# A change to a kernel

A Trainium2 kernel in raw Bass. Each change is traced through the code before it is run; then its result is given, and at the end why.

## The inputs

From the reference program:

~~~python
D_MODEL = 2048
BATCH = 1
SEQ = 256
DEPTH = 1
GRID_W = 64
NA_HEADS = 8
NA_HEAD_DIM = 128
NA_WIDTH = NA_HEADS * NA_HEAD_DIM
NA_MAX_ROWS = 8
NA_COLS = 16
S5_GROUP = 16
S5_GROUPS = 64
S5_WIDTH = S5_GROUP * S5_GROUPS
S5_STATE = 64
D_FF = 256 * (-(-8 * D_MODEL // (3 * 256)))
IN_COLS = 3 * NA_WIDTH + S5_WIDTH + 2 * D_MODEL
LN_EPS = 1e-5
DEEPNORM_ALPHA = (2.0 * DEPTH) ** 0.25
DEEPNORM_BETA = (8.0 * DEPTH) ** -0.25
kernel_name = "hybrid_natten_s5_gated_deepnorm"
_drawn_inputs = setup_inputs
def setup_inputs(seed: int = 0) -> dict:
    key = jax.random.key(seed)
    ks = jax.random.split(key, 32)
    f32 = jnp.float32
    L = DEPTH
    nrm = lambda k, shape, sc: jax.random.normal(k, shape, f32) * sc
    n = jnp.arange(S5_STATE, dtype=f32)
    return {
        "x": nrm(ks[0], (BATCH, SEQ, D_MODEL), 1.0),
        "w_in": nrm(ks[1], (L, D_MODEL, IN_COLS), D_MODEL ** -0.5),
        "b_gate": nrm(ks[2], (L, 2 * D_MODEL), 0.02),
        "na_rpb": nrm(ks[3], (L, NA_HEADS, 2 * NA_MAX_ROWS - 1, 2 * NA_COLS - 1), 0.1),
        "w_na_out": nrm(ks[4], (L, NA_WIDTH, D_MODEL), NA_WIDTH ** -0.5),
        "s5_a_re": -0.5 + nrm(ks[5], (L, 2, S5_GROUPS, S5_STATE), 0.01),
        "s5_a_im": math.pi * n + nrm(ks[6], (L, 2, S5_GROUPS, S5_STATE), 0.01),
        "s5_log_dt": jax.random.uniform(ks[7], (L, 2, S5_GROUPS), f32, math.log(1e-3), math.log(1e-1)),
        "s5_b_re": nrm(ks[8], (L, 2, S5_GROUPS, S5_STATE, S5_GROUP), (2 * S5_GROUP) ** -0.5),
        "s5_b_im": nrm(ks[9], (L, 2, S5_GROUPS, S5_STATE, S5_GROUP), (2 * S5_GROUP) ** -0.5),
        "s5_c_re": nrm(ks[10], (L, 2, S5_GROUPS, S5_GROUP, S5_STATE), (2 * S5_STATE) ** -0.5),
        "s5_c_im": nrm(ks[11], (L, 2, S5_GROUPS, S5_GROUP, S5_STATE), (2 * S5_STATE) ** -0.5),
        "s5_d": nrm(ks[12], (L, S5_GROUPS, S5_GROUP), 1.0),
        "w_glu": nrm(ks[13], (L, S5_WIDTH, S5_WIDTH), S5_WIDTH ** -0.5),
        "b_glu": nrm(ks[14], (L, S5_WIDTH), 0.02),
        "w_s5_out": nrm(ks[15], (L, S5_WIDTH, D_MODEL), S5_WIDTH ** -0.5),
        "w_out": nrm(ks[16], (L, D_MODEL, D_MODEL), DEEPNORM_BETA * D_MODEL ** -0.5),
        "ln1_g": 1.0 + nrm(ks[17], (L, D_MODEL), 0.02),
        "ln1_b": nrm(ks[18], (L, D_MODEL), 0.02),
        "w_ffn_gate": nrm(ks[19], (L, D_MODEL, D_FF), D_MODEL ** -0.5),
        "w_ffn_up": nrm(ks[20], (L, D_MODEL, D_FF), D_MODEL ** -0.5),
        "w_ffn_down": nrm(ks[21], (L, D_FF, D_MODEL), DEEPNORM_BETA * D_FF ** -0.5),
        "ln2_g": 1.0 + nrm(ks[22], (L, D_MODEL), 0.02),
        "ln2_b": nrm(ks[23], (L, D_MODEL), 0.02),
    }
def setup_inputs(seed=0):
    import zlib
    import numpy as np
    out = dict(_drawn_inputs(seed))
    spreads = {}
    factors = {'b_gate': 52.792,
     'na_rpb': 8.0,
     's5_a_re': 64.0,
     's5_a_im': 60.592,
     's5_log_dt': 62.0,
     's5_b_re': 64.0,
     's5_b_im': 64.0,
     's5_c_re': 64.0,
     's5_c_im': 64.0,
     'b_glu': 56.612,
     'ln1_g': 2.712,
     'ln1_b': 2.726,
     'ln2_g': 8.015,
     'ln2_b': 8.153}
    for name, (base, spread) in spreads.items():
        noise = np.random.default_rng([zlib.crc32(name.encode()), seed]).standard_normal(out[name].shape)
        drawn = base * np.exp(spread * noise) if base else spread * noise
        out[name] = __import__('jax').numpy.asarray(drawn.astype(out[name].dtype))
    for name, factor in factors.items():
        out[name] = (out[name] * factor).astype(out[name].dtype)
    return out
~~~

## The kernel

This version passes the check below. Parts that the changes do not touch are left out, as marked.

~~~python
from contextlib import ExitStack
import numpy as np
import concourse.bass as bass
from concourse import mybir
F32 = mybir.dt.float32
F32R = mybir.dt.float32r
I32 = mybir.dt.int32
ALU = mybir.AluOpType
ACT = mybir.ActivationFunctionType
AX = mybir.AxisListType
P = 128
T = 256
TT = T // P
D = 2048
KD = D // P
HEADS = 8
DH = 128
GRID_W = 64
ROWS = T // GRID_W
# ... lines 20 to 27 left out
DFF = 5632
KF = DFF // P
# ... lines 30 to 32 left out
X_TO_W = {0: 0, 3: 1, 5: 2, 7: 3}
# ... lines 34 to 36 left out
HC = 1024
RAW = 4
SPL = 3
PER_F = 12
TILES = 8
Q = 4
NB = T // Q
# ... lines 44 to 46 left out
TOK = np.arange(T).reshape(NB, Q).T.reshape(-1)
# ... lines 48 to 54 left out
H_WO = H_S5O + KD
H_FF = H_WO + 4 * (KD // 2)
H_DN = H_FF + 4 * KF
# ... lines 58 to 62 left out
N_FF = N_WO + 8
N_DN = N_FF + 2 * KF
U_ORDER = [(0, 0), (1, 0), (2, 0), (0, 1), (1, 1), (2, 1)] + [(n, h) for n in range(3, KS) for h in range(2)]
# ... lines 66 to 78 left out
def build(nc, wstream, xT, xtok, bc_rows, params, bias, cols, lnrows, out):
    ctx = ExitStack()
    with ctx:
# ... lines 82 to 84 left out
        def sem(name):
            return ctx.enter_context(nc.semaphore(name))
        raw = at("raw", [P, RAW, HC], F32, 0)
        whi = at("whi", [P, SPL, HC], F32R, 16)
        wlo = at("wlo", [P, SPL, HC], F32R, 28)
        act16 = at("act16", [P, KD, 2, T], F32R, 40)
        ident = at("ident", [P, P], F32, 72)
        col = at("col", [P, 80], F32, 72.75)
# ... lines 93 to 125 left out
        S = at("S", [P, TT, T], F32, 216.25)
        PT = at("PT", [P, TT, T], F32, 218.25)
        sm = at("sm", [P, 4, TT], F32, 220.25)
        act8b = at("act8b", [P, KS, 2, T], F32R, 130)
        mid = at("mid", [P, KF, 2, T], F32R, 74)
        hp = at("hp", [P, TT, D], F32, 162)
# ... lines 132 to 134 left out
        hT = at("hT", [P, 2, 2, T], F32, 202)
# ... lines 136 to 138 left out
        ps = [ctx.enter_context(nc.psum_tensor(f"bank{i}", [P, 512], F32)) for i in range(8)]
        VB, YB, AB, WB = 3, 5, 6, 7
        u_dram = nc.dram_tensor("u_dram", [P, KS, T], F32, kind="Internal").ap()
        lag_dram = nc.dram_tensor("lag_dram", [P, 7 * 32], F32, kind="Internal").ap()
        v_dram = nc.dram_tensor("v_dram", [T, NW], F32, kind="Internal").ap()
        raw_landed = [sem(f"raw_landed{i}") for i in range(RAW)]
        hi_ready, lo_ready, w_used = sem("hi_ready"), sem("lo_ready"), sem("w_used")
# ... lines 146 to 151 stand in the diff
        zeroed = sem("zeroed")
        v_stored = [sem("v_stored0"), sem("v_stored1")]
        u_stored, u4_staged = sem("u_stored"), [sem("u4_staged0"), sem("u4_staged1")]
        bc_staged = [sem("bc_staged0"), sem("bc_staged1")]
        bp_prod, b_formed, b_spread = sem("bp_prod"), sem("b_formed"), sem("b_spread")
        c_prod, c_formed, c_spread, c0_ready = sem("c_prod"), sem("c_formed"), sem("c_spread"), sem("c0_ready")
        lags_kept, lags_stored, tb_staged = sem("lags_kept"), sem("lags_stored"), sem("tb_staged")
        w_round, w_evac = sem("w_round"), sem("w_evac")
        v_staged = [sem("v_staged0"), sem("v_staged1")]
        bias_staged = [sem("bias_staged0"), sem("bias_staged1")]
        v_ready, v_read = sem("v_ready"), sem("v_read")
        tab_prod, tab_ready, e_mirror, e_ready, r_ready = (sem(n) for n in ("tab_prod", "tab_ready", "e_mirror", "e_ready", "r_ready"))
        w_formed, z_scanned, p_formed, s_ready = (sem(n) for n in ("w_formed", "z_scanned", "p_formed", "s_ready"))
        y_done, fin_step = sem("y_done"), sem("fin_step")
        sc_ready, soft_step, exp_ready, sum_inv = sem("sc_ready"), sem("soft_step"), sem("exp_ready"), sem("sum_inv")
        p_ready, tr_ready, pt_ready, pv_done = sem("p_ready"), sem("tr_ready"), sem("pt_ready"), sem("pv_done")
        att_hi, att_lo = sem("att_hi"), sem("att_lo")
        gelu_done, ys_hi, ys_lo = sem("gelu_done"), sem("ys_hi"), sem("ys_lo")
        ga_sig, gs_sig, na_gated = sem("ga_sig"), sem("gs_sig"), sem("na_gated")
        glu_sig, glu_y, glu_hi, glu_lo = (sem(n) for n in ("glu_sig", "glu_y", "glu_hi", "glu_lo"))
        so_gated, mix_ready, mix_hi, mix_lo = sem("so_gated"), sem("mix_ready"), sem("mix_hi"), sem("mix_lo")
        xtok_landed, ln1_landed, ln2_landed = sem("xtok_landed"), sem("ln1_landed"), sem("ln2_landed")
        stat_ready, sqrt_loaded, var_ready, sd_ready, ln_step, norm_ready = (
            sem(n) for n in ("stat_ready", "sqrt_loaded", "var_ready", "sd_ready", "ln_step", "norm_ready"))
        hT_odd = sem("hT_odd")
        hT_psum, hT_f32, hT_hi, hT_lo, h_step = (sem(n) for n in ("hT_psum", "hT_f32", "hT_hi", "hT_lo", "h_step"))
        g_silu, mid_ready, mid_hi, mid_lo = (sem(n) for n in ("g_silu", "mid_ready", "mid_hi", "mid_lo"))
        loop_cross = sem("loop_cross")
        in_cross, x_cross, x_summed = sem("in_cross"), sem("x_cross"), sem("x_summed")
        g_cross, g_summed, u_cross, u_summed = (sem(n) for n in ("g_cross", "g_summed", "u_cross", "u_summed"))
        ln2_norm, ln2_gain, ln2_mul = sem("ln2_norm"), sem("ln2_gain"), sem("ln2_mul")
        ln2_dve, ln2_pool, stored = sem("ln2_dve"), sem("ln2_pool"), sem("stored")
        block = ctx.enter_context(nc.Block())
        def bank_of(n):
            if n < N_V:
                return n
            if n < N_LOOP:
                return (0, 1, 2, 5)[n - N_V]
            if n < N_NA1:
                return n % 3
            if n < N_WO:
                return (0, 1, 2, 3, 4, 7)[(n - N_NA1) % 6]
            if n < N_FF:
                return (5, 6, 4, 7, 0, 1, 2, 3)[n - N_WO]
            if n < N_DN:
                return (n - N_FF) % 6
            return (6 + n - N_DN) % 8
# ... lines 199 to 217 left out
        def _(sp):
            def load(m, c):
                if not (isinstance(m, int) and 12 * m + c < RAW):
                    sp.wait_ge(lo_ready, 12 * m + (c - RAW + 1))
                sp.dma_start(raw[:, c % RAW, :], wstream[bass.ds(12 * m + c, 1), :, :].rearrange("o p n -> p (o n)")
                             ).then_inc(raw_landed[c % RAW], 16)
            def stage_u(f):
                for j in range(Q):
                    sp.dma_start(u4[32 * j:32 * j + 32, f % 2, :, :], u_dram[:, f, NB * j:NB * j + NB]
                                 .rearrange("(q r) c -> r q c", r=32)).then_inc(u4_staged[f % 2], 16)
            def stage_bc(f):
                sp.dma_start(bcn[:, f % 2, :, :, :, :].rearrange("p b r t n -> p (b r t n)"), bc_rows[:, f, :]
                             ).then_inc(bc_staged[f % 2], 16)
            def stage_bias(f):
                sp.dma_start(bm[:, f % 2, :, :], bias[f, :, :].rearrange("p (t n) -> p t n", t=TT)
                             ).then_inc(bias_staged[f % 2], 16)
            def stage_v(f):
                sp.dma_start(vcur[:, f % 2, :, :], v_dram[:, DH * f:DH * f + DH].rearrange("(t p) n -> p t n", p=P)
                             ).then_inc(v_staged[f % 2], 16)
            def stage_tb(f):
                sp.wait_ge(lags_stored, 16 * f + 16)
                if f > 0:
                    sp.wait_ge(y_done, 2 * f - 1)
                for j in range(Q):
                    o = 32 * (Q - 1 - j)
                    sp.dma_start(tb[32 * j:32 * j + 32, :, :, :].rearrange("p q j n -> p q (j n)"),
# ... lines 244 to 250 stand in the diff
                load(0, c)
                if c in (4, 6):
                    stage_bc((c - 4) // 2)
                if c in (10, 12):
                    stage_bias((c - 10) // 2)
                if c == 27:
                    sp.wait_ge(u_stored, 16 * KS)
# ... lines 258 to 260 left out
            for f in range(HEADS):
                for j in range(PER_F):
                    if j == 7:
                        stage_tb(f)
                    if j == 4 and 1 <= f < KS - 1:
                        sp.wait_ge(y_done, 2 * f - 1)
                        stage_u(f + 1)
                    if j == 4 and f + 2 < KS:
                        sp.wait_ge(b_formed, 2 * f + 2)
                        sp.wait_ge(c_formed, 2 * f + 2)
                        sp.wait_ge(c0_ready, 2 * f + 2)
                        stage_bc(f + 2)
                    if j == 10 and 1 <= f < HEADS - 1:
                        sp.wait_ge(att_lo, f)
# ... lines 275 to 277 left out
            for c in range(H_NA1, H_S5O + KD):
                if c == H_S5O:
                    sp.wait_ge(ys_lo, 2)
                if c in (H_S5O, H_S5O + 2, H_S5O + 4, H_S5O + 6):
                    b = slice(256 * (c - H_S5O), 256 * (c - H_S5O) + 512)
                    sp.dma_start(hp[:, :, b], xtok[:, b].rearrange("(t p) n -> p t n", p=P)).then_inc(xtok_landed, 16)
                if c in (H_S5O + 8, H_S5O + 11):
                    n = (c - H_S5O - 8) // 3
                    sp.dma_start(lnrow[:, n, :], lnrows[n:n + 1, :].to_broadcast([P, D])).then_inc(ln1_landed, 16)
# ... lines 287 to 294 left out
            sp.wait_ge(h_step, 16)
            for r in range(2):
                sp.dma_start(lnrow[:, r, :], lnrows[2 + r:3 + r, :].to_broadcast([P, D])).then_inc(ln2_landed, 16)
# ... lines 298 to 302 left out
            for i in LN2_STORES:
                if i in LN2_DVE:
                    sp.wait_ge(ln2_dve, LN2_DVE.index(i) + 1)
                else:
                    sp.wait_ge(ln2_pool, LN2_POOL.index(i) + 1)
                t, b = i // 4, slice(i % 4 * 512, i % 4 * 512 + 512)
                sp.dma_start(out[t * P:(t + 1) * P, b], hp[:, t, b]).then_inc(stored, 16)
            sp.wait_ge(stored, 16 * len(LN2_STORES))
        @block.gpsimd
        def _(pool):
# ... lines 313 to 361 left out
            def form_b(f):
                wide = lambda v: v.rearrange("p (t n m) -> p t n m", n=Q, m=16)
                lo, hi = (pt[:, 2 * i:2 * i + 2, :].rearrange("p a n -> p (a n)") for i in range(2))
# ... lines 365 to 422 left out
        def _(act):
# ... lines 424 to 432 left out
            def spread_b(f):
# ... lines 434 to 438 left out
                for g in range(2):
                    h = slice(64 * g, 64 * g + 64)
                    act.activation(bp[h, :, :, :, 16 * g:16 * g + 16].rearrange("p r t j n -> p (r t j) n"),
                                   pt[h, :, :].rearrange("p a (m n) -> p (a m) n", n=16), ACT.Copy).then_inc(b_spread, 1)
# ... lines 443 to 453 left out
            def form_c0(f):
# ... lines 455 to 459 left out
                for g in range(2):
                    h = slice(64 * g, 64 * g + 64)
                    act.activation(cp[h, f % 2, :, :, 0, 16 * g:16 * g + 16].rearrange("p r t n -> p (r t) n"),
                                   bcn[h, f % 2, 1, :, :, :].rearrange("p r t n -> p (r t) n"), ACT.Copy).then_inc(c0_ready, 1)
            def decay_row(f):
# ... lines 465 to 469 left out
                act.activation(rr[:, :, 1:NB], r4[:, TILES * f:TILES * f + TILES].rearrange("p (t o) -> p t o", o=1)
                               .to_broadcast([P, TILES, NB - 1]), ACT.Copy).then_inc(r_ready, 1)
            def mirror(f):
                h = NB // 2
                act.wait_ge(tab_ready, 2 * f + 2)
                act.activation(ef[:, 0, :, 0:h], ef[:, 0, :, NB - 1:h - 1:-1], ACT.Copy).then_inc(e_mirror, 1)
                act.activation(ef[:, 2, :, 0:h], ef[:, 2, :, NB - 1:h - 1:-1], ACT.Copy, scale=-1.0).then_inc(e_mirror, 1)
                act.wait_ge(e_mirror, 2 * f + 2)
                act.activation(ef[:, 1::2, :, :].rearrange("p e t n -> p e (t n)"),
                               ef[:, 2:3, :, :].rearrange("p e t n -> p e (t n)").to_broadcast([P, 2, TILES * NB]), ACT.Copy,
                               scale=-1.0).then_inc(e_ready, 1)
            def keep_wb(f, g):
# ... lines 482 to 484 left out
                act.activation(wb[:, g % 2, 4 * (g // 2):4 * (g // 2) + 4, :].rearrange("p t n -> p (t n)"), ps[WB][:, :],
                               ACT.Copy).then_inc(w_evac, 1)
            def keep_lags(f):
                act.wait_ge(w_round, W_ROUNDS * f + 5)
                if f > 0:
                    act.wait_ge(lags_stored, 16 * f)
                act.activation(lags[:, :, :].rearrange("p m n -> p (m n)"), ps[WB][:, 0:224], ACT.Copy).then_inc(w_evac, 1)
                act.wait_ge(w_evac, W_ROUNDS * f + 5)
                if f > 0:
                    act.wait_ge(tb_staged, 64 * f)
                act.dma_start(lag_dram, lags[:, :, :].rearrange("p m n -> p (m n)")).then_inc(lags_stored, 16)
            def cross_in(t, c):
                act.wait_ge(w_used, c + 1)
                act.activation(u[:, t, :], ps[bank_of(N_U + t)][:, T:2 * T], ACT.Copy).then_inc(in_cross, 1)
            act.dma_start(scratch[:, 0:3, :], params).then_inc(par_landed, 16)
# ... lines 500 to 506 stand in the diff
                if c in U_EVAC:
                    cross_in(U_EVAC.index(c), c - LAG)
                if c - 2 in U_EVAC:
# ... lines 510 to 524 left out
                if c == 31:
                    keep_lags(0)
# ... lines 527 to 534 left out
            def softmax_norm(f):
                act.wait_ge(sum_inv, f + 1)
                for t in range(TT):
                    act.activation(S[:, t, :], S[:, t, :], ACT.Copy, scale=sm[:, 3, t:t + 1]).then_inc(p_ready, 1)
            def softmax_exp(f):
                act.wait_ge(soft_step, 3 * f + 3)
                for t in range(TT):
                    act.activation(S[:, t, :], S[:, t, :], ACT.Exp, bias=sm[:, 1, t:t + 1],
                                   accum_out=sm[:, 2, t:t + 1]).then_inc(exp_ready, 1)
            def pt_copy(f):
                act.wait_ge(tr_ready, f + 1)
                if f > 0:
                    act.wait_ge(pv_done, f)
                act.activation(PT[:, :, :].rearrange("p t n -> p (t n)"), ps[AB][:, :], ACT.Copy).then_inc(pt_ready, 1)
            def attn_hi(f):
                act.wait_ge(pv_done, f + 1)
                act.activation(act8a[:, f, 0, :], ps[AB][:, 0:T], ACT.Copy).then_inc(att_hi, 1)
            def loop_copy(f, o):
                act.wait_ge(w_used, PER_F * f + (H_LOOP + 2 * o + 2))
                if o < 2 and f >= 2:
                    act.wait_ge(sc_ready, f - 1)
                act.activation(loop_home(f, o), ps[bank_of(N_LOOP + o)][:, T:2 * T], ACT.Copy).then_inc(loop_cross, 1)
# ... lines 557 to 576 stand in the diff
                        if j == 4:
                            form_c0(f + 1)
                            decay_row(f + 1)
                        if j in KEEP_WB:
# ... lines 581 to 590 left out
            def cross(n, used):
                act.wait_ge(w_used, used)
# ... lines 593 to 602 left out
                act.activation(xsum[:, k % 4, :], ps[bank_of(n)][:, T:2 * T], ACT.Copy).then_inc(x_cross, 1)
            act.wait_ge(col_landed, 16)
            for j in range(8):
# ... lines 606 to 616 left out
                if j in (2, 3):
                    b = j - 2
                    act.wait_ge(gelu_done, b + 1)
                    act.activation(act8b[:, 4 * b:4 * b + 4, 0, :], u[:, 4 * b:4 * b + 4, :], ACT.Copy).then_inc(ys_hi, 1)
                if j >= LAG_P:
                    cross(N_NA1 + j - LAG_P, H_NA1 + j - LAG_P + 1)
                if j == 4:
                    act.wait_ge(loop_copied, 6 * HEADS)
                if j >= 4:
                    for t in (2 * j - 8, 2 * j - 7):
                        g = ga[:, t, :]
                        act.activation(g, g, ACT.Sigmoid, bias=col[:, t:t + 1]).then_inc(ga_sig, 1)
# ... lines 629 to 640 left out
            for j in range(8):
                split_hi(0, H_GLU + j)
                t = 8 + j
                act.activation(ga[:, t, :], ga[:, t, :], ACT.Sigmoid, bias=col[:, t:t + 1]).then_inc(ga_sig, 1)
# ... lines 645 to 650 left out
            for j in range(8):
# ... lines 652 to 658 left out
                if j == 3:
                    act.wait_ge(w_used, H_NA2)
# ... lines 661 to 663 left out
                for t in (2 * j, 2 * j + 1):
                    act.activation(gs[:, t, :], gs[:, t, :], ACT.Sigmoid, bias=col[:, 16 + t:17 + t]).then_inc(gs_sig, 1)
# ... lines 666 to 676 left out
            def sd(e):
# ... lines 678 to 683 left out
                act.activation(lnm[:, :, 4:5], lnm[:, :, 1:2], ACT.Sqrt, bias=eps1[:, :]).then_inc(sd_ready, 1)
            def mid_split_hi(n, b):
                act.wait_ge(mid_ready, n + 1)
                act.activation(mid[:, bass.ds(n, 1), 0, :], ev2[:, b:b + 1, :], ACT.Copy).then_inc(mid_hi, 1)
            def cross_gate(m, i, b, c):
                act.wait_ge(w_used, 12 * m + (H_FF + c + 1))
                act.activation(gsum[:, b, :], ps[bank_of(N_FF + 2 * i)][:, T:2 * T], ACT.Copy).then_inc(g_cross, 1)
            def cross_up(n, i, b, used):
                act.wait_ge(w_used, used)
                if not isinstance(n, int) or n >= 2:
                    act.wait_ge(mid_ready, n - 1)
                act.activation(usum[:, b, :], ps[bank_of(N_FF + (2 * i + 1) % 6)][:, T:2 * T], ACT.Copy).then_inc(u_cross, 1)
# ... lines 696 to 699 left out
                act.activation(ev[:, i, :], gsum[:, b, :], ACT.Silu).then_inc(g_silu, 1)
            for c in range(3):
                split_hi(0, H_FF + c)
# ... lines 703 to 719 stand in the diff
            for c in range(4, 12):
                split_hi(0, H_FF + c)
                if c == 6:
                    cross_gate(0, 0, 0, 4)
                if c == 7:
                    gate(0, 0, 0)
                    cross_up(0, 0, 0, H_FF + 6)
# ... lines 727 to 729 left out
                if c == 9:
                    gate(1, 1, 1)
                    cross_up(1, 1, 1, H_FF + 8)
# ... lines 733 to 766 left out
            for i in LN2_POOL:
                t = i // 4
                v = hp[:, t, i % 4 * 512:i % 4 * 512 + 512]
                act.activation(v, v, ACT.Identity, scale=lnm[:, t, 2:3], bias=lnm[:, t, 3:4]).then_inc(ln2_norm, 1)
        @block.vector
        def _(dve):
            def split_lo(m, c):
                dve.wait_ge(hi_ready, 12 * m + (c + 1))
                dve.tensor_tensor(wlo[:, c % SPL, :], raw[:, c % RAW, :], whi[:, c % SPL, :].bitcast(F32), ALU.subtract
                                  ).then_inc(lo_ready, 1)
            def low(o, full, hi, s):
                dve.tensor_tensor(o, full, hi.bitcast(F32), ALU.subtract).then_inc(s, 1)
# ... lines 779 to 888 left out
            def form_c(f, r):
                wide = lambda v: v.rearrange("p (t j n) -> p t j n", j=Q, n=16)
                lo, hi = (mt[:, i, :, :].rearrange("p a n -> p (a n)") for i in range(2))
# ... lines 892 to 896 left out
                if r == 0:
# ... lines 898 to 900 left out
                    dve.tensor_tensor(wide(lo), cr, lr, ALU.mult).then_inc(c_prod, 1)
                    dve.tensor_tensor(wide(hi), ci, li, ALU.mult).then_inc(c_prod, 1)
                    dve.wait_ge(c_prod, n + 2)
                    dve.tensor_tensor(lo, lo, hi, ALU.subtract).then_inc(c_formed, 1)
                else:
                    dve.wait_ge(c_formed, 2 * f + 1)
                    dve.tensor_tensor(wide(hi), cr, li, ALU.mult).then_inc(c_prod, 1)
                    dve.tensor_tensor(wide(mc[:, :]), ci, lr, ALU.mult).then_inc(c_prod, 1)
                    dve.wait_ge(c_prod, n + 2)
                    dve.tensor_tensor(hi, hi, mc[:, :], ALU.add).then_inc(c_formed, 1)
            def parameters(j):
                if j == 3:
                    time_steps(0)
                elif j == 4:
                    time_steps(1)
                elif j == 6:
                    decays(0)
                elif j == 7:
                    decays(1)
                elif j == 9:
                    sines()
                elif j == 11:
                    cosines()
                elif j in (12, 13):
                    gains(j - 12)
                elif j in (14, 15, 16, 17):
                    powers(j - 14)
# ... lines 928 to 934 stand in the diff
                if j in U_EVAC:
                    t = U_EVAC.index(j)
                    dve.wait_ge(in_cross, t + 1)
                    dve.tensor_tensor(u[:, t, :], ps[bank_of(N_U + t)][:, 0:T], u[:, t, :], ALU.add).then_inc(uv_copied, 1)
# ... lines 939 to 941 left out
            for j in range(LAG, 16):
                split_lo(0, H_V + j)
                if j in (5, 7):
                    form_c(0, (j - 5) // 2)
                if j == 8 + LAG:
                    dve.wait_ge(w_used, H_V + 8)
                    for t in range(TT):
                        dve.tensor_copy(vout[:, t, :], ps[bank_of(N_V + t)][:, :]).then_inc(uv_copied, 1)
            def v_last():
                dve.wait_ge(w_used, H_V + 16)
                dve.wait_ge(v_stored[0], 16)
                for t in range(TT):
                    dve.tensor_copy(vout[:, t, :], ps[bank_of(N_V + 2 + t)][:, :]).then_inc(uv_copied, 1)
# ... lines 955 to 989 left out
            def softmax_max(f):
# ... lines 991 to 994 left out
                dve.scalar_tensor_tensor(out=S[:, :, :], in0=ps[AB][:, :].rearrange("p (t n) -> p t n", t=TT), scalar=SCALE,
# ... lines 996 to 1003 left out
            def attn_low(f):
                dve.wait_ge(att_hi, f + 1)
                low(act8a[:, f, 1, :], ps[AB][:, 0:T], act8a[:, f, 0, :], att_lo)
            def loop_add(f, o):
                v = loop_home(f, o)
                dve.wait_ge(loop_cross, 6 * f + o + 1)
                dve.tensor_tensor(v, ps[bank_of(N_LOOP + o)][:, 0:T], v, ALU.add).then_inc(loop_copied, 1)
            dve.wait_ge(col_landed, 16)
            for f in range(HEADS):
                for j in range(PER_F):
# ... lines 1014 to 1028 stand in the diff
                    if f + 1 < KS and j in (5, 7):
                        form_c(f + 1, j // 2 - 2)
                    if j in (0, 2) and f > 0:
                        loop_add(f - 1, 4 + j // 2)
                    if j in (4, 6, 8, 10):
                        loop_add(f, j // 2 - 2)
            def add_cross(n):
                k = n - N_NA1
                dve.wait_ge(x_cross, k + 1)
                dve.tensor_tensor(xsum[:, k % 4, :], ps[bank_of(n)][:, 0:T], xsum[:, k % 4, :], ALU.add).then_inc(x_summed, 1)
# ... lines 1039 to 1043 left out
            for j in range(8):
                split_lo(0, H_NA1 + j)
                if j == 0:
                    attn_low(HEADS - 1)
# ... lines 1048 to 1070 left out
            for j in range(8):
# ... lines 1072 to 1079 left out
                if j >= 4:
                    for t in (2 * (j - 4), 2 * (j - 4) + 1):
                        dve.wait_ge(glu_hi, t + 1)
                        low(act8b[:, t, 1, :], u[:, t, :], act8b[:, t, 0, :], glu_lo)
# ... lines 1084 to 1091 left out
            def mix_low(t):
                dve.wait_ge(mix_hi, t + 1)
                low(act16[:, t, 1, :], ga[:, t, :], act16[:, t, 0, :], mix_lo)
            for j in range(KD):
                split_lo(0, H_S5O + j)
                if j < LAG_P:
                    add_cross(N_S5O - LAG_P + j)
                    na_mult(16 - LAG_P + j)
                if j >= LAG_P:
                    s5o_evac(j - LAG_P)
# ... lines 1102 to 1108 stand in the diff
                dve.wait_ge(*taken(n))
                dve.bn_stats(stats[:, t, b, :], v).then_inc(stat_ready, 1)
            def centre(i):
                t, b = i // 4, slice(i % 4 * 512, i % 4 * 512 + 512)
                dve.scalar_tensor_tensor(out=hp[:, t, b], in0=hp[:, t, b], scalar=lnm[:, t, 0:1], in1=lnrow[:, 0, b],
                                         op0=ALU.subtract, op1=ALU.mult).then_inc(ln2_gain, 1)
            def moments(e, between=None):
                dve.wait_ge(stat_ready, 8 * (e + 1))
                for t in range(TT):
                    dve.bn_aggr(lnm[:, t, 0:2], stats[:, t, :, :].rearrange("p a b -> p (a b)")).then_inc(var_ready, 1)
                dve.wait_ge(var_ready, TT * (e + 1))
# ... lines 1120 to 1127 left out
            for j in range(32):
                split_lo(0, H_WO + j)
# ... lines 1130 to 1132 left out
                    mix_low(KD - LAG_P - 2 + j)
                if j == 4:
                    dve.wait_ge(xtok_landed, 64)
                if j % 8 == 1 and j > 8:
# ... lines 1137 to 1163 stand in the diff
                for i in range(count):
                    for q in range(4):
                        split_lo(m, H_FF + 4 * i + q)
                        if q == 1:
# ... lines 1168 to 1171 left out
            def gate_sum(n, i, b):
                dve.wait_ge(g_cross, n + 1)
                dve.tensor_tensor(gsum[:, b, :], ps[bank_of(N_FF + 2 * i)][:, 0:T], gsum[:, b, :], ALU.add
                                  ).then_inc(g_summed, 1)
            def up(n, i, b):
                dve.wait_ge(u_cross, n + 1)
                dve.tensor_tensor(usum[:, b, :], ps[bank_of(N_FF + (2 * i + 1) % 6)][:, 0:T], usum[:, b, :], ALU.add
# ... lines 1179 to 1219 left out
            for n, i in enumerate(LN2_DVE):
                if n > 0:
                    centre(i)
                t, b = i // 4, slice(i % 4 * 512, i % 4 * 512 + 512)
# ... lines 1224 to 1227 left out
        def _(pe):
            def wait_split(m, c):
                pe.wait_ge(lo_ready, 12 * m + (c + 1))
            def prod_w(m, c, act, k0, kn, bank, start, stop, ready=None):
                s = c % SPL
                for i in range(kn):
                    if ready:
                        ready(k0 + i)
                    hi, lo = (w[:, s, i * P:(i + 1) * P] for w in (whi, wlo))
                    both = act[:, k0 + i, :, :].rearrange("p h n -> p (h n)")
                    pe.matmul(bank[:, :], hi, both, start=start and i == 0, stop=stop and i == kn - 1)
# ... lines 1239 to 1254 stand in the diff
                if o is not None:
                    pe.wait_ge(*taken(o))
# ... lines 1257 to 1266 stand in the diff
                r = W_ROUNDS * f + g
                pe.wait_ge(b_spread, 2 * f + 2)
                if r == 0:
# ... lines 1270 to 1273 left out
                for i in range(4):
                    mm = pe.transpose(ps[WB][:, i * P:(i + 1) * P],
                                      bp[:, g % 2, 4 * (g // 2) + i, :, :].rearrange("p j n -> p (j n)"), ident[:, :])
                mm.then_inc(w_round, 1)
            def blocks(f):
# ... lines 1279 to 1281 left out
                for d in range(2):
                    for r in range(2):
                        for q in range(4):
                            c = cp[:, f % 2, r, 4 * d + q, 0:Q, :]
                            mm = pe.matmul(ps[WB][32 * q:32 * q + 32, (0 if d else 96):(128 if d else 224)], bp[:, r, 4 * d + q, 0 if d else Q - 1, :],
                                           c[:, ::-1, :] if d else c, start=d == 0 and r == 0, stop=d == 1 and r == 1,
                                           skip_group_check=True)
                mm.then_inc(w_round, 1)
            def s5_in(f, d):
# ... lines 1291 to 1297 left out
                for q in range(4):
                    ut = u4[:, f % 2, q, ::-1] if d else u4[:, f % 2, q, :]
                    for r in range(2):
                        o = r * 4 * NB + q * NB
                        mm = pe.matmul(ps[VB + d][:, o:o + NB], wb[:, r, 4 * d + q, :], ut, start=True, stop=True)
                mm.then_inc(v_ready, 1)
            def s5_out(f, d):
# ... lines 1305 to 1315 left out
                for j in range(Q):
                    for r in range(2):
                        for q in range(4):
                            s = sb[:, d, r, q * NB:q * NB + NB - 1]
                            lo = j * NB + (0 if d else 1)
                            mm = pe.matmul(ps[YB][32 * q:32 * q + 32, lo:lo + NB - 1],
                                           cp[:, f % 2, r, 4 * d + q, Q - j if d else j + 1, :], s[:, ::-1] if d else s,
                                           start=False, stop=d == 1 and j == Q - 1 and r == 1, skip_group_check=True)
                mm.then_inc(y_done, 1)
            def scores(f):
# ... lines 1326 to 1328 left out
                for t in range(TT):
                    mm = pe.matmul(ps[AB][:, t * T:(t + 1) * T], qk[:, f % 2, 0, t * P:(t + 1) * P], qk[:, f % 2, 1, :],
                                   start=True, stop=True)
                mm.then_inc(sc_ready, 1)
            def transposes(f):
                pe.wait_ge(p_ready, 2 * f + 2)
                for b in range(TT):
                    for t in range(TT):
                        mm = pe.transpose(ps[AB][:, (b * TT + t) * P:(b * TT + t + 1) * P], S[:, t, b * P:(b + 1) * P],
                                          ident[:, :])
                mm.then_inc(tr_ready, 1)
            def attend(f):
                pe.wait_ge(pt_ready, f + 1)
                pe.wait_ge(v_staged[f % 2], 16 * (f // 2) + 16)
                for b in range(TT):
                    mm = pe.matmul(ps[AB][:, 0:T], vcur[:, f % 2, b, :], PT[:, b, :], start=b == 0, stop=b == TT - 1)
                mm.then_inc(pv_done, 1)
            for j in range(16):
# ... lines 1347 to 1351 left out
                prod_b(H_V + j, act16, 2 * (j % 8), [ps[bank_of(n)], ps[bank_of(n + 1)]], j % 8 == 0, j % 8 == 7)
# ... lines 1353 to 1358 left out
            for f in range(HEADS):
                for j in range(PER_F):
# ... lines 1361 to 1366 left out
                            pe.wait_ge(loop_copied, 6 * f + (o - 2))
                    c = H_LOOP + PER_F * f + j
                    wait_split(0, c)
# ... lines 1370 to 1380 stand in the diff
                            turn_b(f + 1, TURN_B.index(j))
# ... lines 1382 to 1388 stand in the diff
                    pe.wait_ge(att_lo, HEADS)
            for j in range(24):
                h, n = H_NA1 + j, N_NA1 + j
# ... lines 1392 to 1399 left out
                prod_w(0, h, act8b if 8 <= j < 16 else act8a, 0, 8, ps[bank_of(n)], True, True,
                       last_head if j == 0 else None)
            for j in range(KD):
# ... lines 1403 to 1406 left out
                prod_w(0, H_S5O + j, act8b, 0, 8, ps[bank_of(N_S5O + j)], True, True)
            for j in range(32):
                n = N_WO + 2 * (j // 8)
                if j % 8 == 0:
                    wait_bank(n)
                    wait_bank(n + 1)
# ... lines 1413 to 1419 stand in the diff
                    pe.wait_ge(res_added, 8)
                else:
                    pe.wait_ge(hT_hi, g - 3)
                for e in range(2):
                    for t in range(TT):
                        mm = pe.transpose(ps[4 + g % 4][:, e * T + t * P:e * T + (t + 1) * P],
                                          hp[:, t, (2 * g + e) * P:(2 * g + e + 1) * P], ident[:, :])
                mm.then_inc(hT_psum, 1)
            def h_split(kt):
                if kt % 2 == 0:
                    pe.wait_ge(hT_lo, kt // 2 + 1)
                    if kt < 8:
                        h_rows(4 + kt // 2)
            for g in range(4):
                h_rows(g)
            for c, (o, h) in enumerate(FF_ORDER):
                if h == 0:
                    wait_bank(N_FF + o)
                wait_split(0, H_FF + c)
                prod_w(0, H_FF + c, act16, 8 * h, 8, ps[bank_of(N_FF + o)], h == 0, h == 1,
                       h_split if o == 0 else None)
            def ff(m, count=3):
                for i in range(count):
                    for q in range(4):
                        n = N_FF + 2 * i + q // 2
                        if q % 2 == 0:
                            pe.wait_ge(g_silu if q == 0 else mid_ready, 3 * m + (i - 2))
                        wait_split(m, H_FF + 4 * i + q)
                        prod_w(m, H_FF + 4 * i + q, act16, 8 * (q % 2), 8, ps[bank_of(n)], q % 2 == 0, q % 2 == 1)
            with pe.Fori(1, KF // 3) as m:
                ff(m)
            ff(KF // 3, KF % 3)
            for j in range(4 * (KF // 2)):
                b, i = divmod(j, KF // 2)
                n = N_DN + 2 * b
                if i == 0:
                    wait_bank(n)
                    wait_bank(n + 1)
# ... lines 1458 to 1464 stand in the diff
    a = {n: np.asarray(v) for n, v in inputs.items()}
    w = a["w_in"][0]
    def kind_a(m):
# ... lines 1468 to 1477 left out
    ff = np.concatenate([kind_a(a["w_ffn_gate"][0]).reshape(KF, 2, P, HC),
                         kind_a(a["w_ffn_up"][0]).reshape(KF, 2, P, HC)], axis=1).reshape(-1, P, HC)
    ff[0:12] = ff[[2 * n + h for n, h in FF_ORDER]]
    wstream = np.concatenate([kind_a(u)[[2 * n + h for n, h in U_ORDER]], kind_b(v), loop, na[:8], kind_a(a["w_glu"][0]), na[8:],
# ... lines 1482 to 1492 left out
    bias = np.full((HEADS, 2, GRID_W, TT, ROWS, GRID_W), -1e30, np.float32)
# ... lines 1494 to 1499 left out
    bias = bias.transpose(0, 3, 1, 2, 4, 5).reshape(HEADS, T, T)[:, TOK][:, :, TOK]
    bias = bias.reshape(HEADS, TT, P, T).transpose(0, 2, 1, 3).reshape(HEADS, P, TT * T)
# ... lines 1502 to 1515 left out
~~~

## The check

Each version is built for the chip and then run in the instruction-level simulator with its race detector on. The run must end, and the outputs must be finite and agree with the reference within bounds. A version can fail by a data race, a semaphore race, a deadlock, NaN or inf, wrong values, a read of memory that it has not written, or a refusal by the build. The simulator fills memory that was never written with NaN and refuses most reads of bytes that still belong to an earlier tile.

## Change 1, to the kernel above

~~~diff
--- before.py
+++ after.py
@@ -146,6 +146,7 @@
         uv_copied, loop_copied, res_added = sem("uv_copied"), sem("loop_copied"), sem("res_added")
         x_landed = [sem(f"x_landed{i}") for i in range(XP)]
         x_hi, x_lo = sem("x_hi"), sem("x_lo")
+        half_landed, half_hi, half_lo, first_row = sem("half_landed"), sem("half_hi"), sem("half_lo"), sem("first_row")
         col_landed, par_landed = sem("col_landed"), sem("par_landed")
         const_step = sem("const_step")
         par_step, angles_ready, par_done, tab_step = sem("par_step"), sem("angles_ready"), sem("par_done"), sem("tab_step")
@@ -244,7 +245,10 @@
                                  lag_dram[:, o:o + P].rearrange("(q r) m -> r q m", r=32)).then_inc(tb_staged, 16)
             for i in range(XP):
                 sp.dma_start(xraw[:, 2 * i:2 * i + 2, :], xT[:, 2 * i:2 * i + 2, :]).then_inc(x_landed[i], 16)
-                if i in X_TO_W:
+                if i == 0:
+                    for h, landed in enumerate((half_landed, raw_landed[0])):
+                        sp.dma_start(raw[:, 0, 512 * h:512 * h + 512], wstream[0, :, 512 * h:512 * h + 512]).then_inc(landed, 16)
+                elif i in X_TO_W:
                     load(0, X_TO_W[i])
             sp.dma_start(col[:, :], cols).then_inc(col_landed, 16)
             for c in range(RAW, H_LOOP):
@@ -500,7 +504,11 @@
             for i in range(XP):
                 act.wait_ge(x_landed[i], 16)
                 act.activation(act16[:, 2 * i:2 * i + 2, 0, :], xraw[:, 2 * i:2 * i + 2, :], ACT.Copy).then_inc(x_hi, 1)
-                if i in X_TO_W and X_TO_W[i] < 3:
+                if i < 2:
+                    act.wait_ge(raw_landed[0] if i else half_landed, 16)
+                    act.activation(whi[:, 0, 512 * i:512 * i + 512], raw[:, 0, 512 * i:512 * i + 512], ACT.Copy
+                                   ).then_inc(hi_ready if i else half_hi, 1)
+                elif i in X_TO_W and X_TO_W[i] < 3:
                     split_hi(0, X_TO_W[i])
             for c in range(3, H_LOOP):
                 split_hi(0, c)
@@ -557,20 +565,27 @@
             for f in range(HEADS):
                 for j in range(PER_F):
                     split_hi(0, H_LOOP + PER_F * f + j)
-                    if j == 1 and f > 0:
-                        attn_hi(f - 1)
-                        keep_lags(f)
+                    if f > 0:
+                        if j == 0:
+                            softmax_norm(f - 1)
+                        if j == 1:
+                            keep_lags(f)
+                        if j == 2:
+                            pt_copy(f - 1)
+                        if j == 4:
+                            attn_hi(f - 1)
                     if f == 0:
                         if j == 3:
                             store_v(1)
                         if j == 5:
                             stage_v01()
-                    if j == 9:
+                    if j == (11 if f < HEADS - 1 else 9):
                         softmax_exp(f)
-                    if j == 10:
-                        softmax_norm(f)
-                    if j == 11:
-                        pt_copy(f)
+                    if f == HEADS - 1:
+                        if j == 10:
+                            softmax_norm(f)
+                        if j == 11:
+                            pt_copy(f)
                     if f + 1 < KS:
                         if j == 2:
                             spread_b(f + 1)
@@ -703,17 +718,14 @@
             act.wait_ge(const_step, 2)
             sd(0)
             for g in range(8):
-                if g % 2 == 0:
-                    act.wait_ge(hT_psum, g + 1)
-                    if g >= 2:
-                        act.wait_ge(hT_lo, g - 1)
-                    for e in range(2):
-                        t = 2 * g + e
-                        act.activation(hT[:, 0, e, :], ps[4 + g % 4][:, e * T:(e + 1) * T], ACT.Identity,
-                                       scale=col[:, 40 + t:41 + t], bias=col[:, 56 + t:57 + t]).then_inc(hT_f32, 1)
-                    act.wait_ge(hT_f32, g + 2)
-                else:
-                    act.wait_ge(hT_odd, g + 1)
+                t = 2 * g
+                act.wait_ge(hT_psum, g + 1)
+                if g >= 2:
+                    act.wait_ge(hT_lo, g - 1)
+                act.activation(hT[:, g % 2, 0, :], ps[4 + g % 4][:, 0:T], ACT.Identity, scale=col[:, 40 + t:41 + t],
+                               bias=col[:, 56 + t:57 + t]).then_inc(hT_f32, 1)
+                act.wait_ge(hT_f32, g + 1)
+                act.wait_ge(hT_odd, g + 1)
                 act.activation(act16[:, 2 * g:2 * g + 2, 0, :], hT[:, g % 2, :, :], ACT.Copy).then_inc(hT_hi, 1)
                 if g == 5:
                     split_hi(0, H_FF + 3)
@@ -928,7 +940,11 @@
             for i in range(XP):
                 dve.wait_ge(x_hi, i + 1)
                 low(act16[:, 2 * i:2 * i + 2, 1, :], xraw[:, 2 * i:2 * i + 2, :], act16[:, 2 * i:2 * i + 2, 0, :], x_lo)
-                if i in X_TO_W and X_TO_W[i] < 3:
+                if i < 2:
+                    b = slice(512 * i, 512 * i + 512)
+                    dve.wait_ge(hi_ready if i else half_hi, 1)
+                    low(wlo[:, 0, b], raw[:, 0, b], whi[:, 0, b], lo_ready if i else half_lo)
+                elif i in X_TO_W and X_TO_W[i] < 3:
                     split_lo(0, X_TO_W[i])
             for j in range(3, H_V + LAG):
                 split_lo(0, j)
@@ -1014,15 +1030,15 @@
                     split_lo(0, H_LOOP + PER_F * f + j)
                     if j == 1 and f == 0:
                         v_last()
-                    if j == 2 and f > 0:
+                    if j == 4 and f > 0:
                         attn_low(f - 1)
                     if j in (1, 3):
                         scan(f, j // 2)
                     if j in (2, 4):
                         turn_back(f, j // 2 - 1)
-                    if j == 8:
+                    if j == (10 if f < HEADS - 1 else 8):
                         softmax_max(f)
-                    if j == 9:
+                    if j == (11 if f < HEADS - 1 else 9):
                         softmax_inverse(f)
                     if j == 10:
                         finish(f)
@@ -1102,7 +1118,10 @@
                 if j >= LAG_P + 2:
                     mix_low(j - LAG_P - 2)
             def residual(n, h, t, b):
-                dve.wait_ge(w_used, h + 1)
+                if b == 3 and t == 0:
+                    dve.wait_ge(first_row, 1 if n < N_DN else 2)
+                else:
+                    dve.wait_ge(w_used, h + 1)
                 v = hp[:, t, b * 512:(b + 1) * 512]
                 dve.scalar_tensor_tensor(out=v, in0=v, scalar=ALPHA, in1=ps[bank_of(n)][:, :], op0=ALU.mult, op1=ALU.add
                                          ).then_inc(res_added, 1)
@@ -1137,27 +1156,34 @@
                     for t in range(TT):
                         b = j // 8 - 1
                         residual(N_WO + 2 * b + t, H_WO + 8 * b + 7, t, b)
-            for c in range(2):
-                split_lo(0, H_FF + c)
+            split_lo(0, H_FF)
             for t in range(TT):
                 residual(N_WO + 6 + t, H_WO + 31, t, 3)
             moments(0)
-            for b in range(4):
+            def normalise(b):
                 for t in range(TT):
                     v = hp[:, t, b * 512:(b + 1) * 512]
                     dve.tensor_scalar(v, v, lnm[:, t, 2:3], lnm[:, t, 3:4], ALU.mult, ALU.add).then_inc(norm_ready, 1)
-            split_lo(0, H_FF + 2)
+            def gain_odd(g):
+                t = 2 * g + 1
+                dve.wait_ge(hT_psum, g + 1)
+                if g > 1:
+                    dve.wait_ge(hT_lo, g - 1)
+                dve.tensor_scalar(hT[:, g % 2, 1, :], ps[4 + g % 4][:, T:2 * T], col[:, 40 + t:41 + t], col[:, 56 + t:57 + t],
+                                  ALU.mult, ALU.add).then_inc(hT_odd, 1)
+            normalise(0)
+            normalise(1)
+            gain_odd(0)
+            normalise(2)
             for g in range(8):
-                if g % 2 == 0:
-                    dve.wait_ge(hT_psum, g + 2)
-                    if g > 0:
-                        dve.wait_ge(hT_lo, g)
-                    for e in range(2):
-                        t = 2 * g + 2 + e
-                        dve.tensor_scalar(hT[:, 1, e, :], ps[4 + (g + 1) % 4][:, e * T:(e + 1) * T], col[:, 40 + t:41 + t],
-                                          col[:, 56 + t:57 + t], ALU.mult, ALU.add).then_inc(hT_odd, 1)
+                if g < 7:
+                    gain_odd(g + 1)
                 dve.wait_ge(hT_hi, g + 1)
                 low(act16[:, 2 * g:2 * g + 2, 1, :], hT[:, g % 2, :, :], act16[:, 2 * g:2 * g + 2, 0, :], hT_lo)
+                if g == 0:
+                    normalise(3)
+                if g in (1, 3):
+                    split_lo(0, H_FF + 1 + g // 2)
                 if g == 5:
                     split_lo(0, H_FF + 3)
             def ff(m, p, count=3):
@@ -1239,16 +1265,18 @@
                     mm = pe.matmul(bank[:, 0:T], lo, act[:, k0 + i, 0, :], start=False, stop=stop and i == kn - 1,
                                    skip_group_check=True)
                 mm.then_inc(w_used, 1)
-            def prod_b(c, act, k0, banks, start, stop):
+            def prod_b(c, act, k0, banks, start, stop, rows_apart=False):
                 s = c % SPL
-                for i in range(2):
+                for n in range(2 * TT):
+                    t, i = (n // 2, n % 2) if rows_apart else (n % 2, n // 2)
                     hi, lo = (w[:, s, i * 512:(i + 1) * 512] for w in (whi, wlo))
-                    for t in range(TT):
-                        a = act[:, k0 + i, 0, t * P:(t + 1) * P]
-                        b = act[:, k0 + i, 1, t * P:(t + 1) * P]
-                        pe.matmul(banks[t][:, :], a, hi, start=start and i == 0, stop=False)
-                        pe.matmul(banks[t][:, :], a, lo, start=False, stop=False)
-                        mm = pe.matmul(banks[t][:, :], b, hi, start=False, stop=stop and i == 1)
+                    a = act[:, k0 + i, 0, t * P:(t + 1) * P]
+                    b = act[:, k0 + i, 1, t * P:(t + 1) * P]
+                    pe.matmul(banks[t][:, :], a, hi, start=start and i == 0, stop=False)
+                    pe.matmul(banks[t][:, :], a, lo, start=False, stop=False)
+                    mm = pe.matmul(banks[t][:, :], b, hi, start=False, stop=stop and i == 1)
+                    if rows_apart and n == 1:
+                        mm.then_inc(first_row, 1)
                 mm.then_inc(w_used, 1)
             def wait_bank(n):
                 o = bank_before(n)
@@ -1257,10 +1285,15 @@
             def x_split(kt):
                 if kt % 2 == 0:
                     pe.wait_ge(x_lo, kt // 2 + 1)
+                if kt == 4:
+                    wait_split(0, 0)
             for j, (n, h) in enumerate(U_ORDER):
                 if h == 0:
                     wait_bank(N_U + n)
-                wait_split(0, j)
+                if j == 0:
+                    pe.wait_ge(half_lo, 1)
+                else:
+                    wait_split(0, j)
                 prod_w(0, j, act16, 8 * h, 8, ps[bank_of(N_U + n)], h == 0, h == 1,
                        x_split if n == 0 else None)
             def turn_b(f, g):
@@ -1370,11 +1403,13 @@
                     prod_w(0, c, act16, 8 * (j % 2), 8, ps[bank_of(n)], j % 2 == 0, j % 2 == 1)
                     if j == 0:
                         s5_in(f, 1)
-                    if j == 5:
+                    if f > 0 and j == 1:
+                        attend(f - 1)
+                    if j == (7 if f < HEADS - 1 else 5):
                         scores(f)
                     if j in (5, 7):
                         s5_out(f, j // 2 - 2)
-                    if j == 9:
+                    if j == (11 if f < HEADS - 1 else 9):
                         transposes(f)
                     if f + 1 < KS:
                         if j in TURN_B:
@@ -1382,7 +1417,7 @@
                         if j == 10:
                             s5_in(f + 1, 0)
                             blocks(f + 1)
-                    if j == 10:
+                    if j == 10 and f == HEADS - 1:
                         attend(f)
             def last_head(kt):
                 if kt == HEADS - 1:
@@ -1413,7 +1448,7 @@
                 wait_split(0, H_WO + j)
                 if j < 8:
                     pe.wait_ge(mix_lo, 2 * j + 2)
-                prod_b(H_WO + j, act16, 2 * (j % 8), [ps[bank_of(n)], ps[bank_of(n + 1)]], j % 8 == 0, j % 8 == 7)
+                prod_b(H_WO + j, act16, 2 * (j % 8), [ps[bank_of(n)], ps[bank_of(n + 1)]], j % 8 == 0, j % 8 == 7, j == 31)
             def h_rows(g):
                 pe.wait_ge(norm_ready, 2 * (g // 2) + 2)
                 if g < 4:
@@ -1458,7 +1493,8 @@
                 wait_split(0, H_DN + j)
                 if b == 0:
                     pe.wait_ge(mid_lo, 2 * i + 2)
-                prod_b(H_DN + j, mid, 2 * i, [ps[bank_of(n)], ps[bank_of(n + 1)]], i == 0, i == KF // 2 - 1)
+                prod_b(H_DN + j, mid, 2 * i, [ps[bank_of(n)], ps[bank_of(n + 1)]], i == 0, i == KF // 2 - 1,
+                       j == 4 * (KF // 2) - 1)
 def kernel(**inputs):
     import concourse.bacc as bacc
     from concourse.bass_utils import run_bass_kernel_spmd
~~~

### Trace

1. The diff in order:
 - Four new semaphores: `half_landed`, `half_hi`, `half_lo`, `first_row`.
 - SP loads chunk 0 as two 512-column halves of `raw` slot 0.
 - ACT and DVE split those halves at `i` 0 and 1.
 - ACT moves `softmax_norm(f-1)` to next-head j=0, `pt_copy` to j=2, `attn_hi` to j=4, and `softmax_exp` to j=11. Head 7 keeps the old slots for its own softmax.
 - ACT evacuates the even half of each `hT` group, using banks 4 to 7.
 - DVE moves `attn_low`, `softmax_max` and `softmax_inverse`.
 - `residual` uses `first_row`. `normalise` and `gain_odd` replace the parity scheme.
 - PE gets `rows_apart`, the `half_lo` wait, and moved `attend`, `scores` and `transposes`.

2. First chunk. SP gives `half_landed` 16 for columns 0:512 and `raw_landed[0]` 16 for 512:1024. ACT waits for `half_landed` at i=0 and `raw_landed[0]` at i=1, raising `half_hi` and then `hi_ready` to 1. DVE follows with `half_lo` 1 and `lo_ready` 1. Can PE read the second half early? Weight slices i=0..3 are columns 0:512, and `if kt == 4: wait_split(0, 0)` runs before slice 4. That wait is `lo_ready` 1, so no. Chunk 4 reloads slot 0 only after `lo_ready` 1, raised by the later of two operations on DVE's strict FIFO. Chunk 1 still takes `hi_ready` to 2 at i=3. The next `raw_landed[0]` step is 32. Counts hold.

3. `prod_b`. With `rows_apart` false, n=0..3 gives (t,i) = (0,0),(1,0),(0,1),(1,1), the old order. With it true the order is (0,0),(0,1),(1,0),(1,1), and `first_row` rises after bank t=0 receives its last product. WO uses banks 2 and 3 for N_WO+6 and +7; DN uses banks 4 and 5. So DVE reads bank 2 while PE writes bank 3, then 4 against 5. The Trainium skill (PSUM) says that different banks do not collide. The waits are 1 and 2 for two increments, and t=1 still waits for `w_used`. Closed.

4. Attention, middle head f=3. PE runs `scores(3)` at j=7, DVE `softmax_max(3)` at j=10, ACT `softmax_exp(3)` at j=11, and DVE `softmax_inverse(3)` at j=11. PE `transposes(3)` at j=11 waits for `p_ready` 8, which comes from ACT at f=4, j=0. Could ACT be held behind PE? With three split slots, chunk (4,0) replaces (3,9), which PE has used before it stops. ACT therefore arrives. PE goes on to (4,1), and `attend(3)` waits for `pt_ready` 4 from ACT at (4,2). Chunk (4,2) replaces (3,11), which is also used. No cycle appears in the printed waits; the body of `split_hi` is not printed.

5. The tail of that head: `attn_hi(3)` at (4,4) waits for `pv_done` 4, and `attn_low(3)` at (4,4) waits for `att_hi` 4. Does bank AB get rewritten sooner? `scores(4)` is at j=7, and its opening waits are left out. PE's chunk wait at (4,7) needs DVE's `split_lo` for j=7, issued after `attn_low(3)`, so FIFO order protects the bank anyway. For f=7, `scores` is at j=5, and DVE reaches j=5 after `attn_low(6)` at j=4. At f=0 none of the previous-head calls run. At f=7, exp, norm, copy and attend keep 9, 10, 11 and 10.

6. Staging and slots. SP at (f,10) waits for `att_lo` f, raised at DVE (f,4). `vcur` slot (f+1)%2 was last read by `attend(f-1)`, which precedes that `att_lo`. `loop_copy` still waits for `sc_ready` f-1 before `qk` slot f%2 is reused. These close on counts.

7. Normalisation order. DVE runs `normalise(0)`, `normalise(1)`, giving `norm_ready` 4. PE issues `h_rows(0)` and (1) at 2, and (2) and (3) at 4. `normalise(2)` gives 6 for groups 4 and 5, and `normalise(3)` after the low part of g=0 gives 8 for groups 6 and 7. PE's `h_rows(4)` wants `norm_ready` 6 and `hT_hi` 1, both reachable. Chunks H_FF+1, +2 and +3 are split at g=1, 3 and 5. PE needs them after kt=7 of the first chunk, which wants `hT_lo` 4 from g=3. No wait cycle.

8. `hT` slots. `gain_odd(2)` in iteration 1 waits for `hT_psum` 3 and `hT_lo` 1. ACT's even half for g=2 also waits for `hT_lo` 1. Both overwrite slot 0 only after group 0's low part. ACT then waits for `hT_f32` 3 and `hT_odd` 3 before the joined copy. `hT_hi` g-3 gates a PE rewrite behind both readers. The bytes and counts are right.

9. Who reads a bank at the same moment? ACT has `act.wait_ge(hT_psum, g + 1)` and reads `ps[4 + g % 4][:, 0:T]`. DVE has `dve.wait_ge(hT_psum, g + 1)` and reads `ps[4 + g % 4][:, T:2 * T]`. At g=2 both target bank 6 on 128 partitions, at bytes 0:1024 and 1024:2048, inside one 2 KiB bank. Does something put one read after the other? `hT_f32` is waited on by ACT in the printed lines. `hT_odd` is waited on by ACT only after its PSUM read has been issued. DVE's `hT_hi` wait covers group 1, not group 2. ACT's even read needs `hT_lo` 1, which DVE also passed.

10. Following g=2 further: DVE passes `hT_lo` 1 at once and starts its read on `hT_psum` 3. ACT reaches the same point after the group 1 `hT_hi`, which does not depend on `gain_odd(2)`. The two reads can overlap. The same holds at g=1 on bank 5 and g=7 on bank 7. The removed code gave whole even groups to ACT and whole odd groups to DVE, so a shared bank is new. The Trainium skill (PSUM) says that two engines on one bank and quadrant collide even when both read disjoint columns, and that readers can get wrong data.

11. Weighing: staging, attention and accumulation changes close on their semaphores. The unordered ACT and DVE reads of banks 4 to 7 stay open and are the earliest defect shown. The doubt is whether the detector reports two reads of disjoint columns as a bank conflict; with no write between them, a detector by bytes would let the version through. The forecast is a PSUM bank conflict.

Verdict before the run: it fails with a data race (chance of passing: 46 in 100).

### Result

The version failed with a data race.

~~~text
PsumBankConflict: PSUM bank conflict (core 0): Activation READ(bank4) and the earlier DVE READ(bank4) both use PSUM bank 4, partitions 0-31, and nothing orders them: the earlier instruction is DVE instruction #729 and engine Activation is only synchronized with DVE instructions through #726.
Prior Instruction I-4722 : DVE TensorScalarPtr wait:S[hT_psum]>=1 out=[dt.float32@hT_97_set+256:[[1024, 128], [1, 256]]] in=[dt.float32@bank4_set+256:[[512, 128], [1, 256]], dt.float32@col_54_set+41:[[80, 128], [1, 1]], dt.float32@col_54_set+57:[[80, 128], [1, 1]]] op0=AluOpType.mult reverse0=False op1=AluOpType.add reverse1=False apply_transpose=False is_tensor_scalar_addr=False is_scalar_tensor_tensor=False is_tensor_tensor_scan=False negate_second_output=False  update:S[hT_odd]++1
Current Instruction I-2619 : ACT Activation wait:S[hT_psum]>=1 out=[dt.float32@hT_97_set:[[1024, 128], [1, 256]]] in=[dt.float32@bank4_set:[[512, 128], [1, 256]], dt.float32@col_54_set+56:[[80, 128], [1, 1]], dt.float32@col_54_set+40:[[80, 128], [1, 1]], 0] func=ActivationFunctionType.Identity  update:S[hT_f32]++1
~~~

## Trying a fix

Steps 9 to 11 found this. The message shows its g=0 case: DVE #729, `gain_odd(0)`, against ACT's even-half read of bank 4; ACT is synchronized only through #726. Moving ACT's existing `hT_odd` wait before its read orders every pair without adding a dependency between groups.

~~~diff
--- before.py
+++ after.py
@@ -721,4 +721,5 @@
                 t = 2 * g
                 act.wait_ge(hT_psum, g + 1)
+                act.wait_ge(hT_odd, g + 1)
                 if g >= 2:
                     act.wait_ge(hT_lo, g - 1)
@@ -726,5 +727,4 @@
                                bias=col[:, 56 + t:57 + t]).then_inc(hT_f32, 1)
                 act.wait_ge(hT_f32, g + 1)
-                act.wait_ge(hT_odd, g + 1)
                 act.activation(act16[:, 2 * g:2 * g + 2, 0, :], hT[:, g % 2, :, :], ACT.Copy).then_inc(hT_hi, 1)
                 if g == 5:
~~~

ACT's read of each bank now follows DVE's completed read of the same group, and DVE's next group uses another bank. `gain_odd(g)` never waits for ACT's copy of group g, which already needed `hT_odd` g+1, so no cycle or count is new. PE's rewrite still follows both reads through `hT_hi`. The remaining risk is a fault after this point, such as the second `first_row` handoff, which the stopped run never reached. Chance of passing: 88 in 100.

The patched version passed the check.

The run confirms that ACT's wait for `hT_odd` before its read removes the conflict, and that the second `first_row` handoff passes in the simulator; the patched version was not run on a chip. The patch cures the fault. It gives up the overlap of the two PSUM reads within one group, while the even and odd split between the engines stays. The printed lines show no other place with this slip.

## Why change 1 failed

The rule that decides comes from the Trainium skill (PSUM): two engines may not access one bank and quadrant at the same time, even when both only read and their columns are disjoint. Before the change each group, and so its bank, was read by one engine, even groups by ACT and odd groups by DVE. The fault is real on a chip when the two reads overlap: the skill gives the collision error on 20 of 20 executes for overlapping ScalarE and VectorE reads, and says that colliding readers mostly get wrong data.

The trace in hindsight. Steps 9 and 10 decided it: the waits for `hT_psum` and, from g=2, for `hT_lo` of an earlier group do not order the two reads against each other. They followed g=2 and added g=1 and g=7; the checker stopped earlier, at g=0, where the same order is missing. The result settles the doubt of step 11: the checker does report two unordered reads of disjoint columns. Step 6 rested on left-out lines for the `stage_v` call and for `loop_home`, step 4 on the unprinted body of `split_hi`, step 3 on the unprinted `residual` calls of the down projection, and step 7 on the unprinted `FF_ORDER`. The patched version keeps those parts and passes, which supports them in the simulator.

To carry over. When work on one PSUM bank and quadrant is divided between two engines, here ScalarE and VectorE, look for a wait between their accesses even if both only read and their columns are disjoint; a shared producer semaphore orders neither against the other.
